# A change to a kernel

A Trainium2 kernel in raw Bass. Each change is traced through the code before it is run; then its result is given, and at the end why.

## The inputs

From the reference program:

~~~python
D_MODEL = 1024
BATCH = 1
SEQ = 512
DEPTH = 2
EPS = 1e-6
HEAD_DIM = 64
BRANCH_W = 512
N_BRANCH = 4
HG_HEADS = 8
HG_DK = 64
HG_DV = 64
HG_CHUNK = 64
MLA_HEADS = 8
MLA_Q_RANK = 256
MLA_KV_RANK = 128
MLA_NOPE = 64
MLA_ROPE = 32
MLA_V = 64
ROPE_BASE = 10000.0
MAX_POS_OFFSET = 4096
DIFF_HEADS = 4
DIFF_QK = 64
DIFF_V = 128
SWA_Q_HEADS = 8
SWA_KV_HEADS = 2
SWA_WINDOW = 128
Q_BLOCK = 128
N_EXPERTS = 16
N_GROUPS = 4
TOP_K = 2
D_FF_EXPERT = 256
IN_SPLITS = (
    HG_HEADS * HG_DK, HG_HEADS * HG_DK, HG_HEADS * HG_DV, HG_HEADS * HG_DV,
    MLA_Q_RANK, MLA_KV_RANK, MLA_ROPE,
    DIFF_HEADS * 2 * DIFF_QK, DIFF_HEADS * 2 * DIFF_QK, DIFF_HEADS * DIFF_V,
    SWA_Q_HEADS * HEAD_DIM, SWA_KV_HEADS * HEAD_DIM, SWA_KV_HEADS * HEAD_DIM,
    N_BRANCH * D_MODEL,
)
N_IN = sum(IN_SPLITS)
SPLIT_POINTS = tuple(sum(IN_SPLITS[:i + 1]) for i in range(len(IN_SPLITS) - 1))
kernel_name = 'hybrid_gated_hgrn2_mla_diff_swa_moe'
~~~

The reference program's inputs, by name, type and shape:

~~~text
x: float32 [1, 512, 1024]
c: float32 [1, 1024]
positions: int32 [1, 512]
ada_w: float32 [2, 1024, 6144]
ada_b: float32 [2, 6144]
norm_mix: float32 [2, 1024]
norm_ffn: float32 [2, 1024]
w_in: float32 [2, 1024, 8864]
hg_lb_logits: float32 [2, 512]
hg_onorm: float32 [2, 64]
mla_q_norm: float32 [2, 256]
mla_kv_norm: float32 [2, 128]
mla_w_uq: float32 [2, 256, 768]
mla_w_ukv: float32 [2, 128, 1024]
mla_qk_norm: float32 [2, 2, 96]
diff_qk_norm: float32 [2, 2, 64]
diff_lam: float32 [2, 4, 64]
diff_onorm: float32 [2, 128]
swa_qk_norm: float32 [2, 2, 64]
swa_sinks: float32 [2, 8]
w_branch: float32 [2, 4, 512, 1024]
w_out: float32 [2, 1024, 1024]
router_w: float32 [1024, 16]
router_bias: float32 [16]
moe_w_gate: float32 [2, 16, 1024, 256]
moe_w_up: float32 [2, 16, 1024, 256]
moe_w_down: float32 [2, 16, 256, 1024]
~~~

## The kernel

This version passes the check below. Parts that the changes do not touch are left out, as marked.

~~~python
import math
from contextlib import ExitStack, contextmanager
import numpy as np
import concourse.bass as bass
from concourse import mybir
from concourse.alu_op_type import AluOpType as ALU
F32, F32R, I32 = mybir.dt.float32, mybir.dt.float32r, mybir.dt.int32
ACT = mybir.ActivationFunctionType
AX = mybir.AxisListType.X
P = 128
D, S, DEPTH = 1024, 512, 2
NT, NC = S // P, D // P
# ... lines 13 to 22 left out
RING = 4
# ... lines 24 to 49 left out
NCOLP = 6 * NC + 2 * NC
PRIMED = "emptied handed slot_used sq_used qk_used attn_used tile_used added params_used qs_ready split_used x_ready".split()
class Program:
    def __init__(self, eng, name, rate):
        self.eng, self.name, self.rate = eng, name, rate
        self.count, self.frames = {}, []
    def value(self, kind, sem, less=0):
# ... lines 57 to 59 left out
        for loop, i, before in self.frames:
# ... lines 61 to 69 left out
    def mark(self, sem, n=1):
        key = "seen", sem.name
        self.count[key] = self.count.get(key, 0) + n
    def next(self, sem, n=1):
        self.mark(sem, n)
        return self.value("seen", sem)
    def so_far(self, sem):
        return self.value("seen", sem)
    def gives(self, sem, n=1):
        key = "sent", sem.name
        self.count[key] = self.count.get(key, 0) + n
        return n
    def given(self, sem, less=0):
        return self.value("sent", sem, less)
# ... lines 84 to 177 left out
def param_count(l):
    return 48 + 16 * len(ROWS) + (32 if l == 0 else 0)
# ... lines 180 to 183 left out
def build(nc, a, out, rate):
    with ExitStack() as ctx:
# ... lines 186 to 193 left out
        X = sb("X", NC, S)
        H = sb("H", NC, S)
        M16 = sb("M16", 4096)
        Y = sb("Y", NB, NT, S)
# ... lines 198 to 201 left out
        SQKV = sb("SQKV", NT, 768)
        SC = sb("SC", 6, S)
        ident = sb("ident", P)
        ones = sb("ones", P)
# ... lines 206 to 210 left out
        pcols = sb("pcols", P)
        colT = sb("colT", NCOLP)
        mod = sb("mod", 6 * NC)
# ... lines 214 to 251 left out
        weigh = sb("weigh", 2, NT)
# ... lines 253 to 259 left out
        spare = sb("spare", D)
        ps = ctx.enter_context(nc.psum_tensor("ps", [P, 8, 512], F32))
        def signal(name):
            return ctx.enter_context(nc.semaphore(name))
        def signals(name, n=2):
            return [signal(f"{name}{i}") for i in range(n)]
        filled, emptied, handed = (signals(n, 8) for n in ("filled", "emptied", "handed"))
        slot_loaded, slot_used = (signals(n, RING) for n in ("slot_loaded", "slot_used"))
        (sq_ready, sq_used, d_ready, e_ready, qs_ready, ks_ready, qk_used, attn_used, tile_used,
         added, split_used, high_ready, split_ready) = (signals(n) for n in (
             "sq_ready", "sq_used", "d_ready", "e_ready", "qs_ready", "ks_ready", "qk_used",
             "attn_used", "tile_used", "added", "split_used", "high_ready", "split_ready"))
        place_loaded, over_loaded = signals("place_loaded", SLOTS), signals("over_loaded", AHEAD)
# ... lines 273 to 281 stand in the diff
        (inputs_loaded, seteven_loaded, params_loaded, out_stored) = (signal(n) for n in (
            "inputs_loaded", "seteven_loaded", "params_loaded", "out_stored"))
        gates_stored, gates_loaded = signals("gates_stored"), signals("gates_loaded")
        vector_step, scalar_step, pool_step = (
            signal(n) for n in ("vector_step", "scalar_step", "pool_step"))
        (constants_ready, setup_ready, tables_ready, gates_done, gates_copied, gates_ready,
         gates_used, stage_done, x_spilled, x_back, even_loaded, odd_loaded,
         params_used, lamsum_ready, lamexp_ready, h_ready, decay_step, log_ready,
# ... lines 290 to 296 stand in the diff
             "params_used", "lamsum_ready", "lamexp_ready", "h_ready",
             "decay_step", "log_ready", "k_ready",
# ... lines 299 to 305 stand in the diff
        x_dram = nc.dram_tensor("x_cols", (P, NC * S), F32).ap()
        y_dram = nc.dram_tensor("y_rows", (2 * S, D), F32).ap()
        block = ctx.enter_context(nc.Block())
# ... lines 309 to 311 left out
        def bank(b, n=512):
            return ps[:, b, 0:n]
        def bank3(b, k, n):
            return ps[:, b, 0:k * n].rearrange("p (k n) -> p k n", k=k)
        def tt(t):
            return slice(t * P, (t + 1) * P)
        def heads(ap, n):
            return ap.rearrange("p (h d) -> p h d", h=n)
        def flat(ap):
            return ap.rearrange("p a b -> p (a b)")
# ... lines 322 to 325 left out
        def half(ap, j, a):
# ... lines 327 to 341 left out
        sqkv = flat(SQKV[:, :, :])
# ... lines 343 to 348 left out
        sc = flat(SC[:, :, :])
# ... lines 350 to 390 left out
        where_both = sc[:, 2 * S:2 * S + 4 * NT * BLOCKS].rearrange("p (f n b) -> p f n b", f=2, b=BLOCKS)
        place_of, whole = heads(sc[:, 5 * S:5 * S + 2 * NT * NE], 2), heads(sc[:, 5 * S + 128:5 * S + 320], 3)
        over = sc[:, 5 * S + 320:5 * S + 320 + EXTRA * NE]
        iota_i = nc.alloc_sbuf_tensor_at("iota_i", [P, P], I32, offset=place["SC"])
        gated = [sc[:, i * S:i * S + FF] for i in range(2)]
        hidden = [sc[:, i * S + FF:(i + 1) * S] for i in range(2)]
        hidden_T = heads(sc[:, 4 * S:4 * S + FF], 2)
        y_rows = flat(CM[:, :, :])[:, 0:D], spare[:, 0:D]
        y_two = [heads(flat(Y[:, t]), 2) for t in range(NT)]
# ... lines 400 to 405 stand in the diff
            return SQKV[:, t, 0:512].rearrange("p (a g d) -> p g a d", a=4, g=2)[:, u]
        def norm_of(step, t):
            if step == "hg_norm":
                return hgO[:, t], SC[:, 0], HEADS, HD
            if step == "c_norm":
                w, at = ((QR, 0), (KVR, QR))[t]
                return CM[:, :, at:at + w], sc[:, 0:NT * w], NT, w
            if step == "up":
                return qk_tile[t % 2], sc[:, 0:1536], 2 * HEADS, QKD
# ... lines 415 to 420 left out
        def _(eng):
            p = Program(eng, "sp", rate)
            def alone():
                eng.sem_inc(waited, 1)
# ... lines 425 to 454 left out
            def rows_of_ada(l, section, i, to, sem):
                w = layer("ada_w", l).rearrange("(k p) n -> p k n", p=P)
                eng.dma_start(heads(to, 2), w[:, 2 * i:2 * i + 2, bass.ds(section * D, D)]).then_inc(sem, p.gives(sem, 16))
            def row_load(l, i):
                rows_of_ada(l, 1, i, late_ada[i], row_loaded[i])
            def params(l):
                eng.wait_ge(params_used, p.so_far(params_used))
# ... lines 462 to 482 left out
            for l in range(DEPTH):
# ... lines 484 to 493 left out
                def late(i):
                    for u in range(2):
                        w = layer("ada_w", l).rearrange("(k p) n -> p k n", p=P)
                        eng.dma_start(heads(late_ada[i % 2 * 2 + u], NC),
                                      w[:, :, bass.ds(4 * D + (2 * i + u) * 256, 256)]).then_inc(
                            (even_loaded, odd_loaded)[i % 2], p.gives((even_loaded, odd_loaded)[i % 2], 16))
                FIRST = dict(hf="hf", hq="hq", hi="hi", hg="hg", cq="cq", ckv="ckv", c="dq", d="sq", gate="gate")
                for key in RING_ORDER:
# ... lines 502 to 510 left out
                    if kind == "ada":
                        if i >= RING:
                            ada_load(l, key)
                    elif kind == "branch":
                        if i >= 4:
                            eng.wait_ge(gates_used, p.next(gates_used))
# ... lines 517 to 523 stand in the diff
                        if i == 3:
                            for n in range(2):
                                eng.wait_ge(gates_stored[n], p.given(gates_stored[n]))
                                alone()
# ... lines 528 to 567 left out
                for t in range(NT):
                    eng.wait_ge(h_copied, p.next(h_copied, 2))
                    alone()
                    eng.dma_start(hd[:, t], h_tok[t]).then_inc(h_stored, p.gives(h_stored, 16))
                for b, m in RELEASES:
                    p.mark(expert_used)
                    if b + AHEAD < BLOCKS and SEQ[b + AHEAD] < NE:
                        eng.wait_ge(expert_used, p.so_far(expert_used))
                        alone()
                        expert(b + AHEAD, m)
                if l + 1 < DEPTH:
                    done_at = p.so_far(expert_used) - len(RELEASES) + 1
                    for i in range(RING - 1):
                        eng.wait_ge(expert_used, done_at + last_use({j: at for at, j in slot_ring.items()}[
# ... lines 582 to 602 left out
        def _(eng):
# ... lines 604 to 606 left out
            def alone():
                eng.sem_inc(waited, 1)
            owed = []
            def later(sem):
                owed.append(sem)
            def free(b):
                eng.wait_ge(emptied[b], p.so_far(emptied[b]))
                eng.wait_ge(handed[b], p.so_far(handed[b]))
            def mm(o, lhsT, rhs, start=True, stop=True, last=False, transpose=False):
                if transpose:
                    ins = nc.tensor.transpose(o, lhsT, rhs)
                else:
                    ins = nc.tensor.matmul(o, lhsT, rhs, start=start, stop=stop)
                if owed and not last:
                    ins.then_inc(owed[0], p.gives(owed.pop(0)))
                return ins
            def turn(o, src, k=P, last=False):
                return mm(o, src, ident[0:k, 0:k], last=last, transpose=True)
# ... lines 625 to 627 left out
            def warm(n, b):
                free(b)
                for _ in range(n):
                    mm(bank(b, 2 * P), ident[:, :], flat(lmask[:, 0:2]))
# ... lines 632 to 645 left out
            def product(b, w, m, ready=None):
                for k in range(NC):
                    if ready is not None:
                        eng.wait_ge(act_ready, ready[k])
# ... lines 650 to 653 left out
            def tokens(key, n=256, banks=(0, 2, 1, 3), order=range(NT)):
# ... lines 655 to 662 left out
                for sem in used:
                    later(sem)
            def features(key, banks, ready=None):
# ... lines 666 to 677 left out
                for sem in used:
                    later(sem)
            def gates(kind, n, units):
# ... lines 681 to 686 left out
                for at in range(lo, hi):
# ... lines 688 to 695 left out
                    if k == NC - 1:
                        ins.then_inc(gates_done, p.gives(gates_done))
                        if c % 2:
                            for sem in used:
                                later(sem)
            eng.wait_ge(ident_ready, p.next(ident_ready))
            eng.wait_ge(inputs_loaded, p.next(inputs_loaded, 64))
            for c in range(NC):
                b = 2 + c % 2
                free(b)
                for t in range(NT):
                    last = t == NT - 1
                    ins = turn(ps[:, b, tt(t)], xin[:, t, tt(c)], last=last)
                    if last:
                        ins.then_inc(filled[b], p.gives(filled[b]))
# ... lines 711 to 716 stand in the diff
                eng.wait_ge(sq_ready[c % 2], p.next(sq_ready[c % 2]))
                ins = mm(bank(2), ones[:, :], SC[:, c % 2], c == 0, c == NC - 1, last=True)
                if c == NC - 1:
                    ins.then_inc(filled[2], p.gives(filled[2]))
                    p.mark(handed[2])
                    later(sq_used[c % 2])
                else:
                    ins.then_inc(sq_used[c % 2], p.gives(sq_used[c % 2]))
            def y_turn(src, br):
                for t in range(NT):
# ... lines 727 to 730 left out
                    else:
                        eng.wait_ge(emptied[t % 2], p.so_far(emptied[t % 2]))
# ... lines 733 to 893 left out
            def section(b, s=0):
                free(b)
                eng.wait_ge(summed, p.next(summed))
                for m in range(NC):
                    last = m == NC - 1
                    ins = mm(ps[:, b, m:m + 1], acc[s][:, tt(m)], ones[:, 0:1], last=last)
                    if last:
                        ins.then_inc(filled[b], p.gives(filled[b]))
                        p.mark(emptied[b])
            def mod_part(n, ks=range(2)):
                w = heads(late_ada[n], 2)
                if ks[0] == 0:
                    if n == 0:
                        free(7)
                        free(6)
                    eng.wait_ge(row_loaded[n], p.next(row_loaded[n], 16))
                for k in ks:
                    c = 2 * n + k
                    for half in range(2):
                        b, last = 7 - half, c == NC - 1
                        ins = mm(ps[0:1, b, :], cact[:, c:c + 1], w[:, k, half * 512:(half + 1) * 512], c == 0, last,
                                 last=last)
                        if last:
                            ins.then_inc(filled[b], p.gives(filled[b]))
                            p.mark(emptied[b])
            def row_section(b):
                free(b)
                for half in range(2):
                    eng.wait_ge(emptied[7 - half], p.so_far(emptied[7 - half]))
                    for m in range(4 * half, 4 * half + 4):
                        last = m == NC - 1
                        ins = mm(ps[:, b, m:m + 1], mod_row[:, tt(m)], ones[0:1, 0:1], last=last)
                        if last:
                            ins.then_inc(filled[b], p.gives(filled[b]))
                            p.mark(emptied[b])
            def do(step, i):
# ... lines 930 to 961 left out
                elif step == "swa_turn":
                    eng.wait_ge(gained, p.next(gained, 4))
                    for t in range(NT):
# ... lines 965 to 972 left out
                        turn(ps[:, 3, 0:P], SQKV[:, t, 512:640], last=True).then_inc(
# ... lines 974 to 986 left out
            mod_part(0)
            mod_part(1)
            free(2)
            eng.wait_ge(summed, p.next(summed))
            for t in range(NT):
                ins = mm(ps[:, 2, tt(t)], ones[:, :], diag[:, tt(t)], last=t == NT - 1)
            ins.then_inc(filled[2], p.gives(filled[2]))
            p.mark(handed[2])
# ... lines 995 to 1012 stand in the diff
                    features(("hf", u), (0, 1), ready if u == 0 else None)
                for u in range(2):
                    features(("hq", u), ((2, 3), (6, 7))[u])
# ... lines 1016 to 1021 left out
                warm(6, 5)
# ... lines 1023 to 1034 left out
                for b in (2, 3):
                    eng.wait_ge(emptied[b], p.so_far(emptied[b]))
# ... lines 1037 to 1053 left out
                for u in range(4):
# ... lines 1055 to 1062 left out
                    for sem in used:
                        later(sem)
# ... lines 1065 to 1129 left out
                def gate_up(j):
                    i = j % 2
                    eng.wait_ge(act_ready, p.next(act_ready, 6))
                    if j >= 2:
                        eng.wait_ge(hidden_ready[i], p.so_far(hidden_ready[i]))
# ... lines 1135 to 1143 left out
                def hidden_turn(j):
                    i = j % 2
                    eng.wait_ge(hidden_ready[i], p.so_far(hidden_ready[i]))
                    if j:
                        eng.wait_ge(hidden_copied, p.so_far(hidden_copied))
                    for k in range(2):
                        ins = turn(ps[:, 3, tt(k)], hidden[i][:, k::2], last=k == 1)
                    ins.then_inc(hidden_turned, p.gives(hidden_turned))
                    p.mark(hidden_copied)
                def down(j):
                    s = (3 * j + 2) % SLOTS
                    w = heads(experts[s], 2)
                    eng.wait_ge(hidden_copied, p.so_far(hidden_copied))
                    if SEQ[j] < NE:
                        eng.wait_ge(place_loaded[s], p.next(place_loaded[s], 16))
                    for f in range(2):
                        if j:
                            eng.wait_ge(y_ready[f], p.so_far(y_ready[f]))
# ... lines 1162 to 1164 left out
                        ins.then_inc(down_done[f], p.gives(down_done[f]))
# ... lines 1166 to 1168 left out
                warm(2, 5)
# ... lines 1170 to 1174 left out
                    if j:
                        down(j - 1)
                    if j < BLOCKS:
                        hidden_turn(j)
# ... lines 1179 to 1205 stand in the diff
            for t in range(NT):
                for f in range(2):
                    free(f)
                    for k in range(4):
                        last = k == 3
                        ins = turn(ps[:, f, tt(k)], X[:, 4 * f + k, tt(t)], last=last)
# ... lines 1212 to 1215 left out
        def _(eng):
            p = Program(eng, "act", rate)
            def split_high(key, parts=None):
                j, n = ring_place(l, key)
                i, m = split_place(l, key)
                size, at = split_size(key), 0
                if parts is None or parts == 0:
                    eng.wait_ge(slot_loaded[j], 64 * (n + 1))
                    eng.wait_ge(split_used[i], m + 1)
                if parts is not None:
                    size, at = SLOT // 4, SLOT // 4 * parts
                act(high[i][:, at:at + size], ring[:, j, at:at + size], ACT.Copy).then_inc(
                    high_ready[i], p.gives(high_ready[i], 4 if parts is None else 1))
            def acts_high(src, dst, after=None):
                for x, y in zip(src, dst):
                    if after is not None:
                        eng.wait_ge(after, p.next(after))
                    act(y, x, ACT.Copy).then_inc(act_high, p.gives(act_high))
# ... lines 1234 to 1247 left out
            for c in range(NC):
                b = 2 + c % 2
                eng.wait_ge(filled[b], p.next(filled[b]))
                act(X[:, c], bank(b), ACT.Copy).then_inc(emptied[b], p.gives(emptied[b]))
# ... lines 1252 to 1255 left out
            for t in range(NT):
                act(flat(H[:, 2 * t:2 * t + 2]), xin[:, t], ACT.Square, accum_out=ssq[:, t:t + 1]).then_inc(
                    squares_ready, p.gives(squares_ready))
            eng.wait_ge(setup_ready, p.next(setup_ready))
            act(lbw[:, 1], lbw[:, 1], ACT.Exp, scale=-1.0).then_inc(scalar_step, p.gives(scalar_step))
# ... lines 1261 to 1272 left out
            def feature_norm(ready=False):
                for c in range(NC):
                    i = c % 2
                    if ready:
                        if c == 2:
                            split_high(("out", 3))
                        eng.wait_ge(handed[i], p.next(handed[i]))
                    eng.wait_ge(sq_used[i], p.so_far(sq_used[i]))
                    p.mark(sq_used[i])
                    act(SC[:, i], X[:, c], ACT.Square).then_inc(sq_ready[i], p.gives(sq_ready[i]))
                mean_root()
            def mean_root():
                eng.wait_ge(filled[2], p.next(filled[2]))
                act(SC[:, 2], bank(2), ACT.Ln, scale=1.0 / D, bias=consts[:, 0:1]).then_inc(
                    scalar_step, p.gives(scalar_step))
                eng.wait_ge(scalar_step, p.given(scalar_step))
                act(SC[:, 2], SC[:, 2], ACT.Exp, scale=-0.5).then_inc(handed[2], p.gives(handed[2]))
# ... lines 1290 to 1348 left out
            def do(step_, i):
# ... lines 1350 to 1362 left out
                elif step_ == "c_turn":
                    for t in range(NT):
                        b = 2 + t % 2
                        eng.wait_ge(filled[b], p.next(filled[b]))
                        act(cT[:, 0:3, tt(t)], bank3(b, 3, P), ACT.Copy).then_inc(
                            emptied[b], p.gives(emptied[b]))
                elif step_ == "up":
                    qk = heads(qk_tile[i % 2], 2 * HEADS)
                    eng.wait_ge(tile_used[i % 2], p.so_far(tile_used[i % 2]))
                    p.mark(tile_used[i % 2])
                    for f in range(2):
                        eng.wait_ge(filled[6 + f], p.next(filled[6 + f]))
                        kv = bank3(6 + f, 4, P)
                        act(qk[:, HEADS + 4 * f:HEADS + 4 * f + 4, 0:NOPE], kv[:, :, 0:NOPE], ACT.Copy).then_inc(
                            scalar_step, p.gives(scalar_step))
                        eng.wait_ge(scalar_step, p.given(scalar_step))
                        act(heads(mlaV[:, i, f * 256:(f + 1) * 256], 4), kv[:, :, NOPE:], ACT.Copy).then_inc(
# ... lines 1380 to 1382 left out
                elif step_ == "turn":
                    for f in range(4):
# ... lines 1385 to 1389 left out
                        act(dst, bank3(b, 4, P)[0:QKD], ACT.Copy).then_inc(sem, p.gives(sem))
                elif step_ == "dif_turn":
                    for t in range(NT):
                        for f in range(2):
                            eng.wait_ge(filled[2 + f], p.next(filled[2 + f]))
                            act((difQ, difK)[f][:, :, tt(t)], bank3(2 + f, 4, P), ACT.Copy).then_inc(
                                emptied[2 + f], p.gives(emptied[2 + f]))
                elif step_ == "swa_turn":
                    for t in range(NT):
                        eng.wait_ge(filled[2], p.next(filled[2]))
                        act(swaQ[:, :, tt(t)], bank3(2, 4, P), ACT.Copy).then_inc(
                            emptied[2], p.gives(emptied[2]))
                        eng.wait_ge(filled[3], p.next(filled[3]))
                        act(swaK[:, tt(t)], bank(3, P), ACT.Copy).then_inc(emptied[3], p.gives(emptied[3]))
                elif step_ == "sweep":
                    sweep(i)
                if (step_, i) in AFTER:
                    split_high(AFTER[step_, i])
            for l in range(DEPTH):
                if l == 0:
                    mean_root()
                    eng.dma_start(x_dram, flat(X[:, :, :])).then_inc(x_spilled, p.gives(x_spilled, 16))
                    eng.wait_ge(setup_ready, p.next(setup_ready))
                    act(sinT[:, :, :], angk[:, 0], ACT.Sin).then_inc(tables_ready, p.gives(tables_ready))
                    act(cosT[:, :, :], angk[:, 1], ACT.Sin).then_inc(tables_ready, p.gives(tables_ready))
# ... lines 1415 to 1425 stand in the diff
                eng.wait_ge(x_spilled, p.given(x_spilled))
                shift(0, H_hi, act_high)
                for u in range(2):
                    split_high(("hq", u))
                L, fb, kf = flat(hgO), flat(hgB), flat(hgK)
# ... lines 1431 to 1433 left out
                act(L, L, ACT.Exp, scale=-1.0).then_inc(scalar_step, p.gives(scalar_step))
# ... lines 1435 to 1442 left out
                act(L, L, ACT.Exp, scale=-1.0).then_inc(scalar_step, p.gives(scalar_step))
# ... lines 1444 to 1446 left out
                for c in range(4):
                    b = (2, 3, 6, 7)[c]
                    eng.wait_ge(filled[b], p.next(filled[b]))
                    act(hgQ[:, c], bank(b), ACT.Silu).then_inc(emptied[b], p.gives(emptied[b]))
# ... lines 1451 to 1453 left out
                for u in range(2):
                    for t in range(NT):
                        b = 2 + t % 2
                        eng.wait_ge(filled[b], p.next(filled[b]))
                        act(TM[:, t, 512 + u * 256:512 + (u + 1) * 256], bank(b, 256), ACT.Silu).then_inc(
# ... lines 1459 to 1469 left out
                for pr in range(4):
                    for j in range(9):
# ... lines 1472 to 1478 left out
                        else:
                            eng.wait_ge(ks_ready[i], p.so_far(ks_ready[i]))
                            eng.wait_ge(qs_ready[i], p.so_far(qs_ready[i]))
                            act(hgE[i], hgB[:, pr], ACT.Exp).then_inc(e_ready[i], p.gives(e_ready[i]))
                        if j == 3:
# ... lines 1484 to 1486 left out
                            act(KdT[pr % 2], bank3(2, 4, P), ACT.Copy).then_inc(emptied[2], p.gives(emptied[2]))
# ... lines 1488 to 1531 left out
                def token_rows(t):
                    for f in range(2):
                        eng.wait_ge(filled[2 + f], p.next(filled[2 + f]))
                        act(h_tok[t][:, f * 512:(f + 1) * 512], bank(2 + f), ACT.Copy).then_inc(
# ... lines 1536 to 1538 left out
                act(rt[:, 0], bank(7, NT * NE), ACT.Copy).then_inc(handed[7], p.gives(handed[7]))
                for t in range(1, NT):
                    token_rows(t)
                def turn_copy(j):
                    for f in range(2):
                        eng.wait_ge(turned[f], p.next(turned[f]))
                        act(rows_hi[j % 2][:, 4 * f:4 * f + 4], bank3((2, 0)[f], 4, P), ACT.Copy).then_inc(
                            act_high, p.gives(act_high))
                def pair_high(j):
# ... lines 1548 to 1553 left out
                    for q in range(4):
                        act(piece(pair_hi[j % 2], q), piece(pair_w[j % AHEAD], q), ACT.Copy).then_inc(
# ... lines 1556 to 1562 left out
                for j in range(BLOCKS + 1):
# ... lines 1564 to 1566 left out
                    if j < BLOCKS:
                        eng.wait_ge(gate_up_done[i], p.next(gate_up_done[i]))
                        act(gated[i], ps[:, 4 + i, 0:FF], ACT.Silu).then_inc(silu_ready, p.gives(silu_ready))
                    if j + 1 < BLOCKS:
                        turn_copy(j + 1)
                    if j:
                        k = (j - 1) % 2
                        eng.wait_ge(down_done[0], p.next(down_done[0]))
                        if j >= 3:
                            eng.wait_ge(y_stored[k], p.next(y_stored[k], 16))
                        act(y_rows[k][:, 0:512], bank(6), ACT.Copy).then_inc(y_ready[0], p.gives(y_ready[0]))
                    if j < BLOCKS:
                        eng.wait_ge(hidden_turned, p.next(hidden_turned))
# ... lines 1580 to 1592 stand in the diff
                    out_stored, p.gives(out_stored, 16))
            eng.wait_ge(out_stored, p.given(out_stored))
        @block.vector
        def _(eng):
            p = Program(eng, "dve", rate)
            def acts_low(src, dst, hi):
                for x, y, h in zip(src, dst, hi):
                    eng.wait_ge(act_high, p.next(act_high))
                    v.tensor_tensor(y, x, h.bitcast(F32), ALU.subtract).then_inc(act_ready, p.gives(act_ready))
            def ada(section, u, s=0, ks=range(NC), l=None):
# ... lines 1603 to 1608 left out
                if u == 2 and ks[-1] == NC - 1:
                    for j, n in places:
                        eng.wait_ge(slot_used[j], n + 2)
                    v.tensor_copy(done[:, s:s + 1], acc[s][:, 0:1]).then_inc(summed, p.gives(summed))
            def ada_late(i, ks):
# ... lines 1614 to 1618 left out
                if ks[-1] == NC - 1 and i % 2:
                        eng.wait_ge(vector_step, p.given(vector_step))
                        v.tensor_copy(done[:, 0:1], acc[0][:, 0:1]).then_inc(summed, p.gives(summed))
# ... lines 1622 to 1636 left out
            def split_low(key, parts=None):
                j = ring_place(l, key)[0]
                i, m = split_place(l, key)
                size, at = split_size(key), 0
                if parts is not None:
                    size, at = SLOT // 4, SLOT // 4 * parts
                eng.wait_ge(high_ready[i], 4 * m + (4 if parts is None else parts + 1))
                ins = v.tensor_tensor(low[j][:, at:at + size], ring[:, j, at:at + size],
                                      high[i][:, at:at + size].bitcast(F32), ALU.subtract)
                if parts is None or parts == 3:
                    ins.then_inc(split_ready[i], p.gives(split_ready[i]))
            def section(b, s):
                eng.wait_ge(filled[b], p.next(filled[b]))
                v.tensor_tensor(mod[:, bass.ds(s, NC)], bank(b, NC), colT[:, bass.ds(s, NC)], ALU.add).then_inc(
                    emptied[b], p.gives(emptied[b]))
# ... lines 1652 to 1656 left out
            def alone():
                eng.sem_inc(waited, 1)
# ... lines 1659 to 1738 left out
            def feature_norm(scale_at, norm_at, low=False):
                v.scalar_tensor_tensor(out=gain[:, :], in0=mod[:, scale_at:scale_at + NC], scalar=1.0,
                                            in1=colT[:, norm_at:norm_at + NC], op0=ALU.add, op1=ALU.mult).then_inc(
                    vector_step, p.gives(vector_step))
                eng.wait_ge(vector_step, p.given(vector_step))
                for c in range(NC):
                    v.scalar_tensor_tensor(out=H[:, c], in0=X[:, c], scalar=gain[:, c:c + 1], in1=SC[:, 2],
                                           op0=ALU.mult, op1=ALU.mult).then_inc(scaled, p.gives(scaled))
                    if low and c:
                        h_low(c - 1)
                if low:
                    h_low(NC - 1)
# ... lines 1751 to 1869 left out
            def do(step_, i):
# ... lines 1871 to 1887 left out
                elif step_ == "up":
                    qk = heads(qk_tile[i % 2], 2 * HEADS)
                    eng.wait_ge(tile_used[i % 2], p.so_far(tile_used[i % 2]))
# ... lines 1891 to 1895 left out
                    for f in range(2):
                        eng.wait_ge(filled[f], p.next(filled[f]))
                        v.tensor_copy(qk_tile[i % 2][:, f * 384:(f + 1) * 384], bank(f, 384)).then_inc(
# ... lines 1899 to 1904 left out
                elif step_ == "section":
                    section(4, i * NC)
                elif step_ == "sweep":
                    sweep(i)
                if (step_, i) in AFTER:
# ... lines 1910 to 1918 stand in the diff
                v.tensor_copy(lbc[:, :], pick(lbt[:, :, :], l)).then_inc(vector_step, p.gives(vector_step))
                eng.wait_ge(vector_step, p.given(vector_step))
# ... lines 1921 to 1930 stand in the diff
                fb = hgB
                for c in range(4):
                    eng.wait_ge(filled[c % 2], p.next(filled[c % 2]))
                    v.tensor_copy(fb[:, c], bank(c % 2)).then_inc(emptied[c % 2], p.gives(emptied[c % 2]))
                    if c == 1:
                        split_low(("hq", 0))
                eng.wait_ge(emptied[0], p.given(emptied[0]))
                eng.wait_ge(emptied[1], p.given(emptied[1]))
                v.tensor_scalar(flat(hgK), flat(fb), -1.0, 0.0, ALU.mult, ALU.min).then_inc(
# ... lines 1940 to 1950 left out
                v.tensor_tensor(flat(fb), flat(fb), flat(hgO), ALU.subtract).then_inc(
# ... lines 1952 to 1957 left out
                v.memset(flat(DQK[:, 0:2]), 0.0).then_inc(vector_step, p.gives(vector_step))
                v.memset(DQK[:, 3], 0.0).then_inc(vector_step, p.gives(vector_step))
                v.memset(flat(Y[:, 0, 2:4]), 0.0).then_inc(vector_step, p.gives(vector_step))
# ... lines 1961 to 2189 left out
                def add_mixed(t):
                    eng.wait_ge(mixed_turned[t % 2], p.next(mixed_turned[t % 2]))
                    for c in range(NC):
                        ins = v.scalar_tensor_tensor(out=X[:, c, tt(t)], in0=ps[:, 4 * (t % 2) + c // 4, tt(c % 4)],
                                                     scalar=mod[:, 5 * NC + c:5 * NC + c + 1], in1=X[:, c, tt(t)],
                                                     op0=ALU.mult, op1=ALU.add)
                    sem = x_ready if t == NT - 1 else mixed_used
                    ins.then_inc(sem, p.gives(sem))
# ... lines 2198 to 2277 left out
                v.tensor_copy(over_i[:, :], over_e[:, 0]).then_inc(routed, p.gives(routed))
# ... lines 2279 to 2283 left out
                v.tensor_copy(find_i[:, :], find[:, 1]).then_inc(routed, p.gives(routed))
                def turn_low(j):
                    for f in range(2):
                        at = slice(4 * f, 4 * f + 4)
                        eng.wait_ge(act_high, p.next(act_high))
# ... lines 2289 to 2291 left out
                def pair_low(j):
                    for q in range(4):
                        eng.wait_ge(act_high, p.next(act_high))
# ... lines 2295 to 2299 left out
                for j in range(BLOCKS + 1):
# ... lines 2301 to 2303 left out
                    if j < BLOCKS:
                        eng.wait_ge(silu_ready, p.next(silu_ready))
# ... lines 2306 to 2309 left out
                    if j:
                        k = (j - 1) % 2
                        eng.wait_ge(down_done[1], p.next(down_done[1]))
# ... lines 2313 to 2331 stand in the diff
                    eng.wait_ge(filled[f], p.next(filled[f]))
                    v.tensor_copy(xin[:, t, f * 512:(f + 1) * 512], bank(f)).then_inc(
                        (emptied, handed)[f][f], p.gives((emptied, handed)[f][f]))
        @block.gpsimd
        def _(eng):
# ... lines 2337 to 2339 left out
            def alone():
                eng.sem_inc(waited, 1)
# ... lines 2342 to 2345 left out
            eng.memset(ident[:, :], 0.0).then_inc(pool_step, p.gives(pool_step))
# ... lines 2347 to 2349 left out
            eng.memset(ones[:, :], 1.0).then_inc(pool_step, p.gives(pool_step))
# ... lines 2351 to 2377 left out
            eng.iota(wrow_i[:, :], pattern=[[NE * P, DEPTH]], base=0, channel_multiplier=1).then_inc(
# ... lines 2379 to 2500 left out
~~~

## The check

Each version is built for the chip and then run in the instruction-level simulator with its race detector on. The run must end, and the outputs must be finite and agree with the reference within bounds. A version can fail by a data race, a semaphore race, a deadlock, NaN or inf, wrong values, a read of memory that it has not written, or a refusal by the build. The simulator fills memory that was never written with NaN and refuses most reads of bytes that still belong to an earlier tile.

## Change 1, to the kernel above

~~~diff
--- before.py
+++ after.py
@@ -273,9 +273,9 @@
         row_loaded = [place_loaded[s] for s in ROW_PLACES]
         early_loaded = [place_loaded[s] for s in EARLY_PLACES]
         (rows_gathered, rows_used, turned, gate_up_done, hidden_ready, down_done,
-         y_ready, y_stored, mixed, mixed_turned) = (signals(n) for n in (
+         y_ready, y_stored, mixed_turned) = (signals(n) for n in (
              "rows_gathered", "rows_used", "turned", "gate_up_done", "hidden_ready",
-             "down_done", "y_ready", "y_stored", "mixed", "mixed_turned"))
+             "down_done", "y_ready", "y_stored", "mixed_turned"))
         y_loaded, lifted = signals("y_loaded", NT), signals("lifted")
         c_loaded = signal("c_loaded")
         ident_ready = signal("ident_ready")
@@ -290,7 +290,7 @@
          k_ready, b_ready, qin_ready, edec_ready, squares_ready,
          sums_ready, rms_ready, gained, rowmax_ready, probs_ready, x_ready,
          h_copied, h_stored,
-         routed, expert_used, silu_ready, hidden_turned, hidden_copied, first_scaled, mixed_used,
+         routed, expert_used, silu_ready, hidden_turned, hidden_copied, diag_ready, mods_filled, mixed_used,
          scaled, summed, act_high, act_ready) = (signal(n) for n in (
              "constants_ready", "setup_ready", "tables_ready", "gates_done", "gates_copied",
              "gates_ready", "gates_used", "stage_done", "x_spilled", "x_back", "even_loaded", "odd_loaded",
@@ -299,7 +299,7 @@
              "b_ready", "qin_ready", "edec_ready", "squares_ready", "sums_ready", "rms_ready",
              "gained", "rowmax_ready", "probs_ready", "x_ready",
              "h_copied", "h_stored", "routed", "expert_used", "silu_ready", "hidden_turned",
-             "hidden_copied", "first_scaled", "mixed_used", "scaled", "summed", "act_high", "act_ready"))
+             "hidden_copied", "diag_ready", "mods_filled", "mixed_used", "scaled", "summed", "act_high", "act_ready"))
         waited = signal("waited")
         h_dram = nc.dram_tensor("h_rows", (S, D), F32).ap()
         gate_dram = nc.dram_tensor("gate_logits", (GATES // 4, P, 4, S), F32).ap()
@@ -400,6 +400,9 @@
         acc = spare[:, 0:D], sc[:, 4 * S:]
         mod_row = spare[0:1, 0:D]
         diag = sc[:, 2 * S:3 * S]
+        weigh_diag = sqkv[:, D:2 * D].rearrange("p (r t s) -> p r t s", r=2, t=NT)
+        x_tile = [heads(sc[:, i * D:(i + 1) * D], NC) for i in range(2)]
+        x_spill = x_dram.rearrange("p (c s) -> p c s", c=NC)
         def swa_cols(t, u):
             if u == 2:
                 return SQKV[:, t, 512:768]
@@ -517,7 +520,7 @@
                             alone()
                             gate_load(i - 2)
                         if i == 4:
-                            eng.wait_ge(x_spilled, p.next(x_spilled, 16))
+                            eng.wait_ge(x_spilled, p.next(x_spilled, 64 if l else 16))
                             alone()
                             eng.dma_start(flat(X[:, :, :]), x_dram).then_inc(x_back, p.gives(x_back, 16))
                         load(key, branch(i), l)
@@ -711,6 +714,27 @@
                         p.mark(emptied[b])
             eng.wait_ge(constants_ready, p.next(constants_ready))
             eng.wait_ge(tables_ready, p.next(tables_ready))
+            def tile_square_sum(t):
+                if t == 0:
+                    free(2)
+                eng.wait_ge(sq_ready[t % 2], p.next(sq_ready[t % 2]))
+                for c in range(NC):
+                    ins = mm(ps[:, 2, tt(t)], ones[:, :], x_tile[t % 2][:, c], c == 0, c == NC - 1, last=c == NC - 1)
+                if t == NT - 1:
+                    ins.then_inc(filled[2], p.gives(filled[2]))
+                    p.mark(handed[2])
+                    later(sq_used[t % 2])
+                else:
+                    ins.then_inc(sq_used[t % 2], p.gives(sq_used[t % 2]))
+            def next_mods():
+                eng.wait_ge(summed, p.next(summed))
+                for m in range(NC):
+                    mm(ps[:, 3, NCOLP + m:NCOLP + m + 1], acc[1][:, tt(m)], ones[:, 0:1])
+                for half in range(2):
+                    eng.wait_ge(emptied[7 - half], p.so_far(emptied[7 - half]))
+                for m in range(NC):
+                    ins = mm(ps[:, 3, NCOLP + NC + m:NCOLP + NC + m + 1], mod_row[:, tt(m)], ones[0:1, 0:1], last=m == NC - 1)
+                ins.then_inc(mods_filled, p.gives(mods_filled))
             def square_sum(c):
                 if c == 0:
                     free(2)
@@ -995,18 +1019,15 @@
             mod_part(2)
             mod_part(3)
             for l in range(DEPTH):
-                free(0)
-                eng.wait_ge(params_loaded, p.next(params_loaded, param_count(l)))
-                alone()
-                turn(ps[:, 0, 0:NCOLP], pcols[0:NCOLP, :], k=NCOLP, last=True).then_inc(
-                    filled[0], p.gives(filled[0]))
-                p.mark(emptied[0])
-                if l:
-                    for c in range(NC):
-                        square_sum(c)
-                    warm(3, 5)
-                row_section(0)
-                section(1, 1)
+                if l == 0:
+                    free(0)
+                    eng.wait_ge(params_loaded, p.next(params_loaded, param_count(l)))
+                    alone()
+                    turn(ps[:, 0, 0:NCOLP], pcols[0:NCOLP, :], k=NCOLP, last=True).then_inc(
+                        filled[0], p.gives(filled[0]))
+                    p.mark(emptied[0])
+                    row_section(0)
+                    section(1, 1)
                 warm(5, 5)
                 ready = [p.next(h_ready) for _ in range(NC)]
                 for u in range(2):
@@ -1179,27 +1200,39 @@
                 for f in range(2):
                     eng.wait_ge(y_ready[f], p.so_far(y_ready[f]))
                     alone()
+                eng.wait_ge(diag_ready, p.next(diag_ready))
                 if l + 1 < DEPTH:
                     for i in ROW_PLACES:
                         p.mark(place_loaded[i], loads(i))
-                    mod_part(0)
-                    mod_part(1)
+                    for n in range(RING):
+                        mod_part(n)
+                    eng.wait_ge(params_loaded, p.next(params_loaded, param_count(l + 1)))
+                    alone()
+                    turn(ps[:, 3, 0:NCOLP], pcols[0:NCOLP, :], k=NCOLP, last=True).then_inc(
+                        mods_filled, p.gives(mods_filled))
+                else:
+                    warm(20, 2)
                 for t in range(NT):
-                    warm(((20, 2, 2, 2), (6, 0, 0, 0))[l + 1 < DEPTH][t], 2)
-                    if l + 1 < DEPTH and t:
-                        mod_part(*((2, (0, 1)), (3, (0,)), (3, (1,)))[t - 1])
-                    eng.wait_ge(mixed[t % 2], p.next(mixed[t % 2]))
+                    if l + 1 == DEPTH and t:
+                        warm(2, 2)
+                    eng.wait_ge(y_loaded[t], p.next(y_loaded[t], 16))
                     if t >= 2:
                         eng.wait_ge(mixed_used, p.next(mixed_used))
-                    for f in range(2):
-                        b = 4 * (t % 2) + f
-                        for k in range(4):
-                            c = 4 * f + k
-                            ins = turn(ps[:, b, tt(k)], y_two[t][:, 1, tt(c)], last=f == 1 and k == 3)
+                    for c in range(NC):
+                        for r in range(2):
+                            ins = mm(ps[:, 4 * (t % 2) + c // 4, tt(c % 4)], y_two[t][:, r, tt(c)], weigh_diag[:, r, t],
+                                     r == 0, r == 1, last=(c, r) == (NC - 1, 1))
                     ins.then_inc(mixed_turned[t % 2], p.gives(mixed_turned[t % 2]))
+                    if l + 1 < DEPTH and t == 2:
+                        tile_square_sum(0)
                 p.mark(mixed_used)
                 p.mark(x_ready)
-                warm(4, 2)
+                if l + 1 < DEPTH:
+                    next_mods()
+                    for t in range(1, NT):
+                        tile_square_sum(t)
+                else:
+                    warm(4, 2)
                 eng.wait_ge(x_ready, p.so_far(x_ready))
                 alone()
                 settle()
@@ -1415,11 +1448,18 @@
                     row_copy()
                 else:
                     exp_and_ln()
-                    eng.wait_ge(x_ready, p.so_far(x_ready))
-                    eng.dma_start(x_dram, flat(X[:, :, :])).then_inc(x_spilled, p.gives(x_spilled, 16))
                     row_copy()
-                    feature_norm()
-                for u in range(2):
+                    for t in range(NT):
+                        sem, i = x_ready if t == NT - 1 else mixed_used, t % 2
+                        eng.wait_ge(sem, p.next(sem))
+                        eng.wait_ge(sq_used[i], p.so_far(sq_used[i]))
+                        p.mark(sq_used[i])
+                        act(x_tile[i], X[:, :, tt(t)], ACT.Square).then_inc(sq_ready[i], p.gives(sq_ready[i]))
+                        eng.dma_start(x_spill[:, :, tt(t)], X[:, :, tt(t)]).then_inc(x_spilled, p.gives(x_spilled, 16))
+                        if t == NT - 2:
+                            split_high(("hf", 0))
+                    mean_root()
+                for u in range(1 if l else 0, 2):
                     split_high(("hf", u))
                 if l == 0:
                     exp_and_ln()
@@ -1580,13 +1620,7 @@
                         act(hidden_T, bank3(3, 2, P), ACT.Copy).then_inc(hidden_copied, p.gives(hidden_copied))
                 for k in range(2):
                     p.mark(y_stored[k], 16)
-                eng.wait_ge(routed, p.next(routed, 2))
-                p.mark(routed, 3)
-                for t in range(NT):
-                    eng.wait_ge(y_loaded[t], p.next(y_loaded[t], 16))
-                    act(y_two[t][:, 0], y_two[t][:, 0], ACT.Copy, scale=weigh[:, 0, t:t + 1]).then_inc(
-                        first_scaled, p.gives(first_scaled))
-                p.mark(x_ready)
+                p.mark(routed, 5)
             for t in range(NT):
                 eng.wait_ge(handed[1], p.next(handed[1]))
                 eng.dma_start(out.rearrange("b (t p) d -> p (b t) d", p=P)[:, t], xin[:, t]).then_inc(
@@ -1910,9 +1944,13 @@
                     split_low(AFTER[step_, i])
             for l in range(DEPTH):
                 at_layer = l
-                eng.wait_ge(filled[0], p.next(filled[0]))
-                v.tensor_copy(colT[:, :], bank(0, NCOLP)).then_inc(emptied[0], p.gives(emptied[0]))
-                eng.wait_ge(emptied[0], p.given(emptied[0]))
+                if l == 0:
+                    eng.wait_ge(filled[0], p.next(filled[0]))
+                    v.tensor_copy(colT[:, :], bank(0, NCOLP)).then_inc(emptied[0], p.gives(emptied[0]))
+                    eng.wait_ge(emptied[0], p.given(emptied[0]))
+                else:
+                    eng.wait_ge(mods_filled, p.next(mods_filled))
+                    v.tensor_copy(colT[:, :], bank(3, NCOLP)).then_inc(vector_step, p.gives(vector_step))
                 eng.wait_ge(params_loaded, p.next(params_loaded, param_count(l)))
                 v.tensor_copy(lic[:, :], pick(litab[:, :, :], l)).then_inc(vector_step, p.gives(vector_step))
                 eng.wait_ge(vector_step, p.given(vector_step))
@@ -1921,10 +1959,16 @@
                 p.mark(filled[6])
                 p.mark(filled[7])
                 split_low(("hf", 0))
-                for s in (1, 0):
-                    section(1 - s, s * NC)
-                for b in range(2):
-                    eng.wait_ge(emptied[b], p.given(emptied[b]))
+                if l == 0:
+                    for s in (1, 0):
+                        section(1 - s, s * NC)
+                    for b in range(2):
+                        eng.wait_ge(emptied[b], p.given(emptied[b]))
+                else:
+                    eng.wait_ge(mods_filled, p.next(mods_filled))
+                    v.tensor_tensor(mod[:, 0:2 * NC], ps[:, 3, NCOLP:NCOLP + 2 * NC], colT[:, 0:2 * NC], ALU.add).then_inc(
+                        vector_step, p.gives(vector_step))
+                    eng.wait_ge(vector_step, p.given(vector_step))
                 eng.wait_ge(handed[2], p.next(handed[2]))
                 feature_norm(NC, 48, low=True)
                 split_low(("hf", 1))
@@ -2313,19 +2357,20 @@
                         if j >= 3:
                             eng.wait_ge(y_stored[k], p.next(y_stored[k], 16))
                         v.tensor_copy(y_rows[k][:, 512:1024], bank(1)).then_inc(y_ready[1], p.gives(y_ready[1]))
+                    if j == 1:
+                        eng.wait_ge(h_stored, p.next(h_stored, 16 * NT))
+                        eng.wait_ge(routed, p.given(routed))
+                        for t in range(NT):
+                            for r in range(2):
+                                ins = v.tensor_scalar(weigh_diag[:, r, t], ident[:, :], weigh[:, r, t:t + 1], None, ALU.mult)
+                        ins.then_inc(diag_ready, p.gives(diag_ready))
                 for k in range(2):
                     p.mark(y_stored[k], 16)
                 if l + 1 < DEPTH:
                     for u in (0, 2):
                         ada(0, u, 1, l=l + 1)
                 for t in range(NT):
-                    eng.wait_ge(first_scaled, p.next(first_scaled))
-                    v.scalar_tensor_tensor(out=y_two[t][:, 1], in0=y_two[t][:, 1], scalar=weigh[:, 1, t:t + 1],
-                                           in1=y_two[t][:, 0], op0=ALU.mult, op1=ALU.add).then_inc(
-                        mixed[t % 2], p.gives(mixed[t % 2]))
-                    if t:
-                        add_mixed(t - 1)
-                add_mixed(NT - 1)
+                    add_mixed(t)
                 eng.wait_ge(x_ready, p.given(x_ready))
             for t in range(NT):
                 for f in range(2):
~~~

### Trace

1. The hunks, in order.
- Semaphores `mixed` and `first_scaled` go; `diag_ready` and `mods_filled` come.
- New views: `weigh_diag` on sqkv 1024:2048, `x_tile` on sc 0:1024 and 1024:2048, and `x_spill` over x_dram.
- SP waits for 64 more of `x_spilled` in layer 1.
- PE gains `tile_square_sum` (bank 2) and `next_mods` (bank 3, columns 64:80).
- PE's layer head runs only for l == 0. The tail runs all four `mod_part`, transposes params into bank 3 and mixes by diagonal matmuls.
- ACT squares and spills X per tile and drops the `first_scaled` scaling.
- DVE reads colT and mod from bank 3, builds the diagonals at j == 1 and drops the mixing.

2. Mixing arithmetic. `mm(ps[:, 4 * (t % 2) + c // 4, tt(c % 4)], y_two[t][:, r, tt(c)], weigh_diag[:, r, t], r == 0, r == 1 ...)` gives out[feature, token] = y[token, feature]·w[token], summed over r. That equals the old scaled sum, transposed. Four groups share a bank, and each `first_mm` clears bits but not data. A group is finished before the next opens, so no partial sum is lost. Values agree.

3. Do the diagonals have a writer first? DVE waits `h_stored` for 64 and its own `routed`, then writes eight [128,128] blocks, 1024 columns, which fill 1024:2048 exactly. Only the eighth increments `diag_ready`; DVE is strict FIFO, so that covers all eight. PE waits `diag_ready` before the tail. What else occupies sqkv stands in left-out lines; the `h_stored` wait covers the token rows if they are there. ident and weigh are SBUF operands and legal for DVE.

4. `y_loaded[t]` moves from ACT to PE, one wait of 16 per t per layer. Is Y overwritten early? The next visible write, the layer-1 memset of Y, is on DVE after `add_mixed(3)`, which waited for the last mixing matmul. ACT's `routed` mark of 5 equals the old 2 + 3.

5. Mixing banks. t = 0 uses banks 0 and 1, t = 1 uses 4 and 5, t = 2 uses 0 and 1 after `mixed_used` reaches 1, and t = 3 uses 4 and 5 after 2. DVE gives `mixed_used` for t = 0, 1, 2 and `x_ready` for t = 3. The extra `p.mark(mixed_used)` brings PE to 3. ACT in layer 1 waits 1, 2, 3 and then x_ready, so the counts agree.

6. Squares. x_tile[0] covers old gated and hidden. ACT reaches it after DVE's `add_mixed(0)`, which follows the PE mix and therefore all `hidden_turn` reads. x_tile[1], 1024:2048, covers SC[:, 2] at 1024:1536. `mean_root` writes SC[:, 2] after `filled[2]`, given by t = 3's last matmul, so every PE read of x_tile is over. acc[1] begins at 2048 and is clear of both. `sq_used`: ACT marks two per parity; PE gives t = 0 and 2 on one, t = 1 directly and t = 3 through `later` on the other. Balanced.

7. Can the new order deadlock? After mix 2, PE waits `sq_ready[0]`, which needs ACT past `row_copy` and `mixed_used` 1. `row_copy` needs banks 7 and 6 from `mod_part`, already issued on PE. Of the mixes, `mixed_used` 1 needs only mix 0. `split_high(("hf", 0))` sits after tile 2's square, and mix 3 does not depend on it. The params and row loads on SP stand in left-out lines; no cycle is printed.

8. Spill. Four DMAs give 64, so with layer 0's 16 both SP's wait and ACT's `given` stand at 80. Only a full total is waited for, which avoids the shared-semaphore hazard of intermediate counts. X is reloaded after that total.

9. Bank 3, columns 0:64, then 64:80. PE issues `turn(ps[:, 3, 0:NCOLP], ...).then_inc(mods_filled)` before the mix loop, value 1. After mix 3, `next_mods` writes `ps[:, 3, NCOLP + m:...]` sixteen times and gives value 2. DVE in layer 1 does `wait_ge(mods_filled, 1)`, then `v.tensor_copy(colT[:, :], bank(3, NCOLP))`, and only later waits for 2. Is the DVE read of bank 3 ordered against the sixteen PE writes?

10. Test of that question from the DVE side. Before the copy, DVE has finished `add_mixed(3)`, which needs `mixed_turned` from mix 3, and its own x_ready. Both precede or are independent of `next_mods`. The first mods_filled wait is met by the params transpose alone. So DVE may read while the sixteen writes are still running.

11. The same from the PE side. `next_mods` waits `summed`, given by DVE's `ada` before `add_mixed(0)`, and `emptied[7]`, `emptied[6]`, given by `row_copy`. None follows the colT copy. PE's `x_ready` wait comes after `next_mods`. Hence no edge exists in either direction.

12. Does the disjointness of columns save it? The Trainium skill's PSUM page says that two engines in one bank × quadrant at the same time collide even at disjoint columns, a TensorE write with a VectorE read included, and that reads come back wrong. Both accesses span all 128 partitions of bank 3. On likely timing PE runs sixteen one-column fp32 matmuls while DVE runs eight operations of `add_mixed(3)`; PE may finish first, but only by duration.

13. Remaining places. DVE's read of columns 64:80 waits for value 2, so it is after all writes. The next PE write to bank 3, in `hq`, comes after `h_ready`, which depends on gain and thus on the mod read. `warm(5, 5)` and `features` on banks 0 and 1 come after PE's x_ready wait, so `add_mixed` has finished. Each of these is ordered.

14. Weighing. Arithmetic, counts and SBUF reuse close. One defect stands: the unordered TensorE writes and VectorE read in bank 3. It is a PSUM bank conflict by ordering, though the bytes differ and the actual durations might keep the two apart. The forecast is a race on bank 3 between `next_mods` and the colT copy; if the check only sees accesses that really overlap, the version may pass.

Verdict before the run: it fails with a data race (chance of passing: 45 in 100).

### Result

The version failed with a data race.

~~~text
RaceCondition: Single-core race (core 0)
WRITE(spare) without proper synchronization with prior op READ(spare) that updates y_stored1 to 176, but this WRITE only waited on y_stored1 >= 160. The prior op is SDMA packets on SWDGE queue 0 (qPoolDynamic) engines 0,1,2,3,4,5,6,7,8,9,10,11,12,13,14,15 (#65 on engine 0).
Prior Instruction I-24387 :  PL DMACopy out=[dt.float32@y_rows_set:[[1024, 1024], [1, 1024]]] in=[dt.float32@spare_set:[[1024, 128], [1, 1024]], dt.int32@find_i_set+15:[[46, 128], [1, 1]], R[Pool_val_1023_24385]] queue=qPoolDynamic mode=Copy oob_is_err=False cce_op=AluOpType.bypass single_packet=False ant_dge_precooked=False  update:S[y_stored1]+=16
Current Instruction I-16249 : ACT Activation wait:S[filled7]>=58 out=[dt.float32@spare_set:[[1024, 1], [1, 512]]] in=[dt.float32@ps_set+3584:[[4096, 1], [1, 512]], 0, 1, 0] func=ActivationFunctionType.Copy  update:S[emptied7]++1
~~~

## Trying a fix

The message pairs the Pool queue's scatter from `spare` (`y_stored1` to 176) with an ACT copy of bank 7 into `spare`. `y_rows[1]` is `spare`, and `mod_row` is its first row, so the writer is likely the left-out `row_copy`. ACT's loop waits only before refilling a row buffer: ten waits of 16 make 160, and the eleventh store is merely counted by `p.mark(y_stored[k], 16)`. Before the change, ACT's `y_loaded[t]` waits and the placing of `mod_part(2)` and `mod_part(3)` behind mixes kept `row_copy` late. The change moved the waits to PE and all `mod_part` calls before them. Step 6 checked `sc`, not `spare`. ACT must see 176. Waiting in place of its mark covers both row buffers, keeps the counts and leaves `mod_part` early. DVE's like mark precedes `mixed_turned`, which follows PE's `y_loaded` waits.

~~~diff
--- before.py
+++ after.py
@@ -1620,5 +1620,5 @@
                         act(hidden_T, bank3(3, 2, P), ACT.Copy).then_inc(hidden_copied, p.gives(hidden_copied))
                 for k in range(2):
-                    p.mark(y_stored[k], 16)
+                    eng.wait_ge(y_stored[k], p.next(y_stored[k], 16))
                 p.mark(routed, 5)
             for t in range(NT):
~~~

ACT now waits for the final store of each row buffer, 176 on `y_stored1` in layer 0, before `row_copy`. The wait advances the count exactly as the mark did. The stores need `y_ready`, given earlier, so no cycle appears in printed lines. The main risk is what this race hid: step 12's bank 3 conflict between `next_mods` and the `colT` copy, if the check judges whole banks, or an ordering in left-out lines that rested on ACT's old waits. Chance of passing: 77 in 100.

The patched version failed with a data race.

~~~text
PsumBankConflict: PSUM bank conflict (core 0): DVE READ(ps) and the earlier PE WRITE(ps) both use PSUM bank 3, partitions 0-31, and nothing orders them: the earlier instruction is PE instruction #4931 and engine DVE is only synchronized with PE instructions through #4923. Two engines may not access one 2048-byte PSUM bank within the same 32-partition quadrant at the same time, reads included and whether or not their bytes overlap (here partitions 0-127 on PE and 0-127 on DVE): the bank is one single-ported RAM per partition and the hardware does not arbitrate. On trn2 the NEFF runs to completion and NRT reports TRAINIUM_NC_ERROR_TYPE_PSUM_COLLISION (NRT_EXEC_COMPLETED_WITH_ERR, code 1004), a colliding read can return corrupted data and a colliding Activation or DVE write is mostly dropped; measured for every pairing of a PE write, an Activation read or write and a DVE read or write in one block, clean across quadrants and across banks. Order the two with a semaphore wait, or put them on different banks. (neuron-cc's scheduler fences such pairs, in a pass concourse does not run; Tile 
~~~

### A second try, on top of the first

The `spare` race is gone; the first try stays. The fault it hid now shows: the bank 3 conflict of steps 9 to 12. The excerpt is cut at its end. After the last matmul of mix 3, `next_mods` first issues eight matmuls from `acc[1]`; if #4923 is that last one, #4931 is the eighth. DVE knows PE through `mixed_turned`, and `mods_filled` at 1 comes from the earlier params transpose, so the `colT` copy reads bank 3 beside those writes. The copy needs the value 2, given by the sixteenth matmul. `next_mods` waits for `summed` and the two `emptied` of `row_copy`, none of which needs `colT`. Raising the first wait to 2 and dropping the second orders both reads with counts unchanged; delaying PE instead would need a new signal back from DVE.

~~~diff
--- before.py
+++ after.py
@@ -1950,5 +1950,5 @@
                     eng.wait_ge(emptied[0], p.given(emptied[0]))
                 else:
-                    eng.wait_ge(mods_filled, p.next(mods_filled))
+                    eng.wait_ge(mods_filled, p.next(mods_filled, 2))
                     v.tensor_copy(colT[:, :], bank(3, NCOLP)).then_inc(vector_step, p.gives(vector_step))
                 eng.wait_ge(params_loaded, p.next(params_loaded, param_count(l)))
@@ -1966,5 +1966,4 @@
                         eng.wait_ge(emptied[b], p.given(emptied[b]))
                 else:
-                    eng.wait_ge(mods_filled, p.next(mods_filled))
                     v.tensor_tensor(mod[:, 0:2 * NC], ps[:, 3, NCOLP:NCOLP + 2 * NC], colT[:, 0:2 * NC], ALU.add).then_inc(
                         vector_step, p.gives(vector_step))
~~~

At 2 every write of `next_mods` is complete, so both DVE reads of bank 3 follow it. DVE has given `summed` and finished `add_mixed` by then, and ACT's `row_copy` does not wait for `colT`, so no cycle is printed. The add to `mod` still follows the copy through `vector_step`. What remains is a third fault later in layer 1, perhaps in left-out lines that relied on removed waits. Chance of passing: 84 in 100.

The patched version passed the check.

The run confirms both orderings under the simulator; the patched version was not run on a chip. The patch cures both faults. The `y_stored[0]` wait and both waits in the last layer go beyond the reported race, and neither was tested alone. DVE's `colT` copy, and the parameter picks and `split_low(("hf", 0))` behind it, can no longer overlap `next_mods`. The first cause's reading of `row_copy` as the writer rests on left-out lines.

## Why change 1 failed

A count advanced by `p.mark` orders nothing; a wait does. The Trainium skill's DMA page makes the full completion count the ordering, so a chip would be harmed too, whenever the copy lands before the DMA has read that row. Before the change, ACT passed its `y_loaded[t]` waits and then a wait for `x_ready` before `row_copy`; the diff took both from in front of it, and the first try named only the `y_loaded[t]` waits. That the gathered rows followed the stores is presumed, an edge in left-out lines.

For bank 3, the skill's PSUM page asks for a semaphore between engines by bank × quadrant. A wait for 1 does not cover writes that the second increment follows. Before the change, `colT` was copied from bank 0, and `emptied[0]` freed that bank for PE's next section.

The trace in hindsight. The forecast named a real fault, which the second run confirmed, but not the one that stopped the first run. Step 14's "One defect stands" is false: `spare` was a second. Its "SBUF reuse close" is false for the same reason, since the reuse of `spare` was never checked. Step 4 said `y_loaded[t]` "moves from ACT to PE" yet checked only Y and the `routed` count, not what else the ACT wait protected; step 7 followed `row_copy` to banks 7 and 6 but not to its destination. Steps 3 and 7 leaned on left-out lines. Steps 9 to 12 hold, but step 14's remark that the version may pass if only real overlaps count was needless: the check reports bank 3 because nothing orders the two engines.

To carry over. When a wait is removed from one engine or moved to another, list every later access on the first engine, aliased buffers included, and find what still orders each behind the earlier accesses that it conflicts with; a DMA completion that was only marked as counted orders nothing. When a semaphore counts several writes to one PSUM bank, let a read on another engine wait for the last write that may be in flight beside it, or hold the later writes until the read is done.
